# A change to a kernel

A Trainium2 kernel in raw Bass. Each change is traced through the code before it is run; then its result is given, and at the end why.

## The inputs

From the reference program:

~~~python
D_MODEL = 1024
BATCH = 1
SEQ = 256
DEPTH = 2
HEAD_DIM = 64
ROPE_DIM = HEAD_DIM // 4
ROPE_THETA = 500000.0
NORM_EPS = 1e-6
NEG = -1e30
BAND_BLOCK = 128
MAX_POS_OFFSET = 4096
NSA_HEADS = D_MODEL // HEAD_DIM
NSA_KV_HEADS = 4
NSA_GROUP = NSA_HEADS // NSA_KV_HEADS
CMP_BLOCK = 32
CMP_STRIDE = 16
CMP_HIDDEN = 4 * HEAD_DIM
SEL_BLOCK = 64
SEL_TOPN = 8
FORCE_SCORE = 1e4
WIN = 512
NSA_Q_CHUNK = 64
NSA_IN = NSA_HEADS * HEAD_DIM + 6 * NSA_KV_HEADS * HEAD_DIM + 3 * NSA_HEADS
DIL_PATTERNS = ((128, 1), (512, 4), (2048, 16))
N_DIL = len(DIL_PATTERNS)
DIL_HEADS = D_MODEL // HEAD_DIM
DIL_IN = N_DIL * 3 * DIL_HEADS * HEAD_DIM
D_FF = ((8 * D_MODEL + 3 * 256 - 1) // (3 * 256)) * 256
N_NSA_LAYERS = (DEPTH + 1) // 2
N_DIL_LAYERS = DEPTH // 2
kernel_name = 'hybrid_nsa_dilated_swiglu_trunk'
_drawn_inputs = setup_inputs
def setup_inputs(seed: int = 0) -> dict:
    key = jax.random.key(seed)
    ks = jax.random.split(key, 20)
    f32 = jnp.float32
    def nrm(k, shape, fan_in):
        return jax.random.normal(k, shape, f32) * (fan_in ** -0.5)
    def gain(k, shape):
        return 1.0 + 0.02 * jax.random.normal(k, shape, f32)
    nA, nB = N_NSA_LAYERS, N_DIL_LAYERS
    x = jax.random.normal(ks[0], (BATCH, SEQ, D_MODEL), f32)
    positions = (jax.random.randint(ks[1], (BATCH, 1), 0, MAX_POS_OFFSET, jnp.int32)
                 + jnp.arange(SEQ, dtype=jnp.int32)[None, :])
    return {
        'x': x,
        'positions': positions,
        'norm_mix_pre': gain(ks[2], (DEPTH, D_MODEL)),
        'norm_mix_post': gain(ks[3], (DEPTH, D_MODEL)),
        'norm_ffn_pre': gain(ks[4], (DEPTH, D_MODEL)),
        'norm_ffn_post': gain(ks[5], (DEPTH, D_MODEL)),
        'ffn_w_gu': nrm(ks[6], (DEPTH, D_MODEL, 2 * D_FF), D_MODEL),
        'ffn_w_down': nrm(ks[7], (DEPTH, D_FF, D_MODEL), D_FF),
        'nsa_w_in': nrm(ks[8], (nA, D_MODEL, NSA_IN), D_MODEL),
        'nsa_cmp_pos': 0.1 * jax.random.normal(ks[9], (nA, CMP_BLOCK, HEAD_DIM), f32),
        'nsa_cmp_wk1': nrm(ks[10], (nA, CMP_BLOCK * HEAD_DIM, CMP_HIDDEN), CMP_BLOCK * HEAD_DIM),
        'nsa_cmp_wk2': nrm(ks[11], (nA, CMP_HIDDEN, HEAD_DIM), CMP_HIDDEN),
        'nsa_cmp_wv1': nrm(ks[12], (nA, CMP_BLOCK * HEAD_DIM, CMP_HIDDEN), CMP_BLOCK * HEAD_DIM),
        'nsa_cmp_wv2': nrm(ks[13], (nA, CMP_HIDDEN, HEAD_DIM), CMP_HIDDEN),
        'nsa_w_o': nrm(ks[14], (nA, NSA_HEADS * HEAD_DIM, D_MODEL), NSA_HEADS * HEAD_DIM),
        'dil_w_in': nrm(ks[15], (nB, D_MODEL, DIL_IN), D_MODEL),
        'dil_w_o': nrm(ks[16], (nB, DIL_HEADS * HEAD_DIM, D_MODEL), DIL_HEADS * HEAD_DIM),
    }
def setup_inputs(seed=0):
    import zlib
    import numpy as np
    out = dict(_drawn_inputs(seed))
    spreads = {}
    factors = {'norm_ffn_post': 3.511}
    for name, (base, spread) in spreads.items():
        noise = np.random.default_rng([zlib.crc32(name.encode()), seed]).standard_normal(out[name].shape)
        drawn = base * np.exp(spread * noise) if base else spread * noise
        out[name] = __import__('jax').numpy.asarray(drawn.astype(out[name].dtype))
    for name, factor in factors.items():
        out[name] = (out[name] * factor).astype(out[name].dtype)
    return out
~~~

## The kernel

This version passes the check below. Parts that the changes do not touch are left out, as marked.

~~~python
from contextlib import ExitStack
import numpy as np
import concourse.bass as bass
from concourse import mybir
ALU = mybir.AluOpType
ACT = mybir.ActivationFunctionType
AX = mybir.AxisListType.X
F32 = mybir.dt.float32
# ... lines 9 to 14 stand in the diff
MT = S // P
KT = D // P
DH = 64
H = D // DH
HK = 4
G = H // HK
FF = 2816
FJ = FF // 256
EPS = 1e-6
NEG = -1e30
SCALE = DH ** -0.5
# ... lines 26 to 31 left out
RING = 7
# ... lines 33 to 39 left out
N_FFN0 = 16
FFN_PIECES = 3 * FJ
N_DIL = N_FFN0 + FFN_PIECES
N_DILO = N_DIL + 36
N_FFN1 = N_DILO + 4
N_END = N_FFN1 + FFN_PIECES
# ... lines 46 to 55 left out
        self.e, self.g, self.chunk, self.kind, self.pat, self.m, self.qk_no = e, g, chunk, kind, pat, m, qk_no
def dil_tiles():
    tiles, chunk, qk_no = [], 0, 0
    for g in range(DIL_G):
        kinds = dil_chunks(g)
        order = [(i, m) for i in range(len(kinds)) for m in range(MT)]
        if g == 0:
            order[1], order[2] = order[2], order[1]
        for i, m in order:
            kind, pat = kinds[i]
            tiles.append(Tile(len(tiles), g, chunk + i, kind, pat, m, qk_no if kind == QK else None))
# ... lines 67 to 72 stand in the diff
def pair_start(g, t):
    slots = [2 * x.e for x in TILES if x.g == g + 1]
    return slots[0] + 2 + (3 if len(slots) == 8 else 4) * t
def pairs_at(s, phase):
    return [(g, t) for g in range(DIL_G - 1) for t in range(4) if pair_start(g, t) + phase == s]
def value_phase(g, t):
    return 3 if t < 3 and pair_start(g, 1) - pair_start(g, 0) == 3 else 4
def values_at(s):
    return [(g, t) for g in range(DIL_G - 1) for t in range(4) if pair_start(g, t) + value_phase(g, t) == s]
class Piece:
    def __init__(self, n0):
        self.n0 = n0
# ... lines 85 to 87 left out
    def slot(self):
        return self.n0 % RING
    def loaded(self):
        return 16 * (self.n0 // RING + 1)
    @property
    def woven(self):
        if N_DIL <= self.n0 < N_DILO:
            return True
        for first in (N_FFN0, N_FFN1):
            k = self.n0 - first
# ... lines 98 to 105 left out
def view(t, off, dims, p0=0, n=P):
    width = int(np.prod(t.shape[1:]))
    return bass.AP(t, p0 * width + off, [[width, n]] + [list(d) for d in dims])
def build(nc, x, positions, norm_mix_pre, norm_mix_post, norm_ffn_pre, norm_ffn_post, ffn_w_gu,
# ... lines 110 to 112 left out
    with ctx:
        place = [(int(nc.sbuf_base) + 31) // 32 * 32]
        def sb(name, shape, dt=F32, at=None):
            size = int(np.prod(shape[1:])) * mybir.dt.size(dt)
            if at is None:
                at = place[0]
                place[0] = (at + size + 31) // 32 * 32
            assert at + size <= nc.sbuf_usable_end, name
            return nc.alloc_sbuf_tensor_at(name, shape, dt, offset=at)
# ... lines 122 to 126 left out
        w_hi = sb("w_hi", [P, RING, PIECE], F32R)
        w1_k = sb("w1_k", [P, RING, PIECE], at=at_hi)
        at_lo = zone(RING * PIECE * 4)
        w_lo = sb("w_lo", [P, RING, PIECE], F32R, at=at_lo)
        w_raw = sb("w_raw", [P, RING, PIECE], at=at_lo)
# ... lines 132 to 137 left out
        xt_hi, xt_lo = (sb(f"xt_{k}", [P, KT, S], F32R, at=at_xt + i * KT * S * 4) for i, k in enumerate(("hi", "lo")))
        xd_hi, xd_lo = (sb(f"xd_{k}", [P, KT, XT_PITCH], F32R, at=at_xt + i * KT * XT_PITCH * 4)
                        for i, k in enumerate(("hi", "lo")))
# ... lines 141 to 149 left out
        at_a = zone(45056)
        g_ffn = sb("g_ffn", [P, D], at=at_a + 12288)
        q_t = sb("q_t", [P, H // 2, S], at=at_a)
        gw_hi = sb("gw_hi", [P, KT, P], F32R, at=at_a)
        gw_lo = sb("gw_lo", [P, KT, P], F32R, at=at_a + 4096)
        gw_raw = sb("gw_raw", [P, KT, P], at=at_a + 12288)
        qu_t = sb("qu_t", [P, H // 4, S], at=at_a + 8192)
        tb = sb("tb", [P, 16, 2, HK, 16], at=at_a + 12288)
        probs_b = sb("probs_b", [P, 4, 512], at=at_a + 12288)
        k_both = sb("k_both", [P, 2, HK, S], at=at_a + 20480)
        v_nsa = sb("v_nsa", [P, 2, MT, HK * DH], at=at_a + 28672)
        vc_bd = sb("vc_bd", [P, 2, 2 * G * DH], at=at_a + 32768)
        pc_t = sb("pc_t", [P, 2 * MT, P], at=at_a + 36864)
        junk_nsa = [sb("junk_nsa0", [P, D], at=at_a + 8192), sb("junk_nsa1", [P, D], at=at_a + 40960)]
        stage_nsa = sb("stage_nsa", [P, MT, 512], at=at_a + 40960)
        qk_t = sb("qk_t", [P, 4, 4, S], at=at_a)
        v0 = sb("v0", [P, 2, MT, 4 * DH], at=at_a + 16384)
        v12 = sb("v12", [P, 3, MT, 2, 4 * DH], at=at_a + 20480)
        ot_hi_s = sb("ot_hi_s", [P, 6, S], F32R, at=at_a + 32768)
        ot_lo_s = sb("ot_lo_s", [P, 6, S], F32R, at=at_a + 38912)
# ... lines 170 to 175 stand in the diff
        st_lo = sb("st_lo", [P, 512], F32R, at=at_s + 2048)
        end_hi = sb("end_hi", [P, 512], F32R, at=at_s + 4096)
        end_lo = sb("end_lo", [P, 512], F32R, at=at_s + 6144)
        stage_rot = sb("stage_rot", [P, MT, 512], at=at_s)
        stage_dil = sb("stage_dil", [P, 2, 512], at=at_s)
        p_t2 = sb("p_t2", [P, 2, 512], at=at_s + 4096)
        mask_nsa = sb("mask_nsa", [P, 2 * P], BF16, at=at_s + 9216)
        mask_c = sb("mask_c", [P, MT, 16], at=at_s + 9728)
        valid_c = sb("valid_c", [P, MT, 16], at=at_s + 9856)
        cos2 = sb("cos2", [P, MT, ROT], at=at_s + 9984)
        sin2 = sb("sin2", [P, MT, ROT], at=at_s + 10112)
# ... lines 187 to 207 left out
        pos_i = sb("pos_i", [P, MT], I32, at=at_a + 8192)
        pos_f = sb("pos_f", [P, MT], at=at_a + 8256)
        ang = sb("ang", [P, MT, 8], at=at_a + 8320)
        turns = sb("turns", [P, MT, 8], at=at_a + 8448)
        half_pi = sb("half_pi", [P, MT, 8], at=at_a + 8576)
        rope_a = sb("rope_a", [P, 8, ROT], at=at_s + 8192)
        rope_b = sb("rope_b", [P, 8, ROT], at=at_s + 8704)
        ps = ctx.enter_context(nc.psum_tensor("ps", [P, 8, 512], F32))
        def bank(b, off=0, n=512):
            return ps[:, b, off:off + n]
        def xt_bank(b, m, half):
            return {0: 4 + 2 * m + half, 2: 4 + m + 2 * half}.get(b, 6 + half)
        def xt_views(b, m, half, kt, dst):
            b_xt = xt_bank(b, m, half)
            return bank(b_xt, P * (kt % 4), P), dst[:, kt, m * P:(m + 1) * P]
        def pair_nsa(s):
            return s // 8, s // 4 % 2, s % 4
        def probs_of_nsa(w):
# ... lines 226 to 235 stand in the diff
            return 8 * g + 2 * t, 8 * g + 2 * t + 1
        def qk_slot(g, pat):
            return (3 * g + pat) % 4
        OT_BANK, PT_BANK = 7, 6
        def score_bank(w):
            return 4 + w % 2
        def ot_home(kt):
            return (ot_hi_s, ot_lo_s, kt) if kt < 6 else (xt_hi, xt_lo, kt)
        def dil_unit(i):
            return i // 2, i % 2
        def ot_dst(g, lo, c, n):
# ... lines 247 to 253 left out
        def sem(name):
            return ctx.enter_context(nc.semaphore(name))
        raw_loaded = [[sem(f"raw_loaded{i}_{k}") for k in range(2)] for i in range(RING)]
        hi_ready, lo_ready, piece_used = sem("hi_ready"), sem("lo_ready"), sem("piece_used")
# ... lines 258 to 290 left out
        hid_sum, hid_exp, hid_ready = sem("hid_sum"), sem("hid_exp"), sem("hid_ready")
        kc_sum, kc_out, vc_out = sem("kc_sum"), sem("kc_out"), sem("vc_out")
        hid_psum, hid_out = sem("hid_psum"), sem("hid_out")
        sc_sum, sc_ready, pc_exp, pc_ready = sem("sc_sum"), sem("sc_ready"), sem("pc_exp"), sem("pc_ready")
        pct_psum, pct_out = sem("pct_psum"), sem("pct_out")
        scores = [sem(f"scores{i}") for i in range(2)]
        masked = [sem(f"masked{i}") for i in range(2)]
        expd = [sem(f"expd{i}") for i in range(2)]
        normed = [sem(f"normed{i}") for i in range(2)]
        pt_psum = [sem(f"pt_psum{i}") for i in range(2)]
        pt_out = [sem(f"pt_out{i}") for i in range(2)]
# ... lines 302 to 317 stand in the diff
                    sp.dma_start(view(w_raw, pc.slot * PIECE + c, dims), src)\
                      .then_inc(raw_loaded[pc.slot][k], 16)
            def chunk(n, w, c0, between=None):
                wv = w.rearrange("(k p) c -> p k c", p=P)
                for half in range(2):
                    if half and between:
                        between()
                    load(n + half, *[(wv[:, 4 * half + k:4 * half + k + 2, bass.ds(c0, 512)], 512 * k,
                                      [[512, 2], [1, 512]]) for k in (0, 2)])
            def x_load(m):
                sp.dma_start(h[:, m, :], x[0, m * P:(m + 1) * P, :]).then_inc(x_loaded[m], 16)
# ... lines 329 to 331 left out
            sp.dma_start(gw_raw[:, :, 0:48], nsa_w_in[0].rearrange("(k p) c -> p k c", p=P)[:, :, 2560:2608])\
              .then_inc(gw_loaded, 16)
            sp.dma_start(pos_i[:, :], bass.AP(positions.tensor, 0, [[1, P], [P, 2]]),
                         allow_slow_non_contiguous=True).then_inc(pos_loaded, 16)
            chunk(Piece(N_SEL), w_in, 1536)
            for dst, w in ((w2k[:, :, 0, :], nsa_cmp_wk2), (w2k[:, :, 1, :], nsa_cmp_wk2), (w2v[:, :, :], nsa_cmp_wv2)):
                sp.dma_start(dst, w[0].rearrange("(k p) d -> p k d", p=P)).then_inc(w2_loaded, 16)
            def cmp_w1(pc, half):
                sp.wait_ge(piece_used, pc.n0 - RING + 1)
                for k, (w, dst) in enumerate(((nsa_cmp_wk1, w1_k), (nsa_cmp_wv1, w_raw))):
                    wv = w[0].rearrange("(k p) c -> p k c", p=P)
                    sp.dma_start(view(dst, pc.slot * PIECE, [[256, 8], [1, 256]]),
                                 wv[:, 8 * half:8 * half + 8, :]).then_inc(raw_loaded[pc.slot][k], 16)
# ... lines 345 to 352 left out
            def ffn_loads(n0, layer):
                gu = ffn_w_gu[layer].rearrange("(k p) (s c) -> p k s c", p=P, s=2)
                dn = ffn_w_down[layer].rearrange("(k p) c -> p k c", p=P)
                def gu_load(pc, j):
                    for half in range(2):
                        load(pc + half, *[(gu[:, 4 * half:4 * half + 4, s, bass.ds(j * 256, 256)], 256 * s,
                                           [[512, 4], [1, 256]]) for s in range(2)])
                def dn_load(pc, j):
                    load(pc, *[(dn[:, bass.ds(j * 2 + k, 1), :], D * k, [[D, 1], [1, D]]) for k in range(2)])
                def step(pc, j):
                    gu_load(pc, j)
                    dn_load(pc + 2, j - 1)
                gu_load(Piece(n0), 0)
                step(Piece(n0 + 2), 1)
                for it in range((FJ - 3) // 2):
                    for s in range(2):
                        step(Piece(n0 + 5 + 6 * it + 3 * s), it * 2 + (2 + s))
                step(Piece(n0 + 3 * FJ - 4), FJ - 1)
                dn_load(Piece(n0 + FFN_PIECES - 1), FJ - 1)
            out_proj(N_NSAO, nsa_w_o)
            ffn_loads(N_FFN0, 0)
            wv_dil = dil_w_in[0].rearrange("(k p) c -> p k c", p=P)
            def dil_chunk(n, cols):
                for half in range(2):
                    load(Piece(n + half), *[(wv_dil[:, 4 * half:4 * half + 4, c:c + 256], 256 * k,
                                             [[512, 4], [1, 256]]) for k, c in enumerate(cols)])
            n = N_DIL
            for g in range(DIL_G):
                for kind, pat in dil_chunks(g):
                    c = g * 4 * DH
                    dil_chunk(n, {QK: (3 * D * pat + c, 3 * D * pat + D + c),
                                  V01: (2 * D + c, 5 * D + c),
                                  V2: (8 * D + c, 8 * D + c + 4 * DH)}[kind])
# ... lines 386 to 391 stand in the diff
                sp.dma_start(out[0].rearrange("(p m) c -> m p c", m=MT)[m, :, half * 512:(half + 1) * 512],
                             h[:, m, half * 512:(half + 1) * 512]).then_inc(out_stored, 16)
            sp.wait_ge(out_stored, 16 * 2 * MT)
        @block.gpsimd
        def _(pool):
            done = [0]
            def link(ins):
                done[0] += 1
                ins.then_inc(pool_step, 1)
                pool.wait_ge(pool_step, done[0])
# ... lines 402 to 427 left out
            def post_gain(b, w, layer):
                pool.dma_start((g_post, g_ffn)[b == 2][:, :], bass.AP(w.tensor, layer * D, [[0, P], [1, D]]))\
# ... lines 430 to 444 left out
                link(pool.affine_select(out=p1, in_=p1, compare_op=ALU.is_ge, fill=-NEG,
                                        base=0, pattern=[[-1, 64]], channel_multiplier=1))
                link(pool.memset(p2, -NEG))
                for d in range(0, 64, 4):
                    link(pool.affine_select(out=p2, in_=p2, compare_op=ALU.not_equal, fill=0.0,
                                            base=cls - 1 - d, pattern=[[-1, 64]], channel_multiplier=1))
                    if cls == 0:
                        last = mask_dil[rows, 0, DIL_N - 1:DIL_N]
                        link(pool.affine_select(out=last, in_=last, compare_op=ALU.not_equal, fill=0.0,
                                                base=-d, pattern=[[-1, 1]], channel_multiplier=1))
# ... lines 455 to 460 stand in the diff
                    post_gain(b + 1, *nexts[b])
                else:
                    pool.wait_ge(h_ready[2][0], MT)
                    pool.dma_start(h_rows.rearrange("(m p) c -> p m c", m=MT), h[:, :, :]).then_inc(h_saved, 16)
                    pool.wait_ge(h_saved, 16)
                    pool.wait_ge(xt_psum[2], 2 * MT)
                    pool.wait_ge(sq_h[2], MT)
# ... lines 468 to 473 stand in the diff
                if isinstance(n, int):
                    n = Piece(n)
                if n.n0 >= N_END:
                    return
                for k in halves:
                    act.wait_ge(raw_loaded[n.slot][k], n.loaded())
                    if k == 0 and n.woven:
                        act.wait_ge(raw_loaded[n.slot][1], n.loaded())
                    c = 1024 * k
                    act.activation(w_hi[:, n.slot, c:c + 1024], w_raw[:, n.slot, c:c + 1024], ACT.Copy)\
                       .then_inc(hi_ready, 1)
            def xt_out(b, m, half, gain):
                act.wait_ge(xt_psum[b], 2 * m + half + 1)
                for k in range(4):
                    kt = 4 * half + k
                    src, dst = xt_views(b, m, half, kt, xd_hi if b == 2 else xt_hi)
                    ins = act.activation(dst, src, ACT.Copy, scale=g_t[:, 8 * gain + kt:8 * gain + kt + 1])
                ins.then_inc(xt_hi_ready[b], 1)
            squares = []
            def square(b, src, total, done, value):
# ... lines 494 to 496 left out
                squares.append((done, value))
                dst = tmp[:, k % 2, :] if b == 0 else junk_nsa[k % 2][:, :] if b == 1 else junk[:, k % 2, :]
                act.activation(dst[:, 0:src.shape[-1]], src, ACT.Square,
                               accum_out=ssq[:, total:total + 1]).then_inc(done, 1)
# ... lines 501 to 509 left out
            act.activation(rs[:, MT:MT + 1], ident[:, 0:1], ACT.Copy)
# ... lines 511 to 524 left out
            act.activation(gw_hi[:, :, :], gw_raw[:, :, :], ACT.Copy).then_inc(gw_hi_ready, 1)
            ev = [0]
            def proj_evac(dsts):
# ... lines 528 to 532 left out
                for dst, src in dsts(m):
                    ins = act.activation(dst, src, ACT.Copy, scale=rs[:, m:m + 1])
# ... lines 535 to 540 left out
            def turn_evac(parts):
                act.wait_ge(turned[0], tv[0] + 1)
                for dst, src, *scale in parts:
                    ins = act.activation(dst, src, ACT.Copy, scale=scale[0] if scale else 1.0)
# ... lines 545 to 557 left out
            def pair_k(m, b):
                act.wait_ge(turned[0], m + 1)
                act.activation(view(pair, m * P, [[S, 4], [1, P]], n=64),
                               view(ps, b * 512, [[P, 4], [1, P]], n=64), ACT.Copy)
                lo = 1 if m == 0 else 0
                act.activation(view(pair, m * P - 1 + lo, [[S, 4], [1, P - lo]], p0=64, n=64),
                               view(ps, b * 512 + lo, [[P, 4], [1, P - lo]], p0=64, n=64), ACT.Copy)\
# ... lines 565 to 573 left out
            act.activation(gates_t[:, :], ps[0:48, 3, 0:256], ACT.Copy).then_inc(gate_copied, 1)
# ... lines 575 to 577 left out
            for m in range(MT):
                ins = act.activation(gates[:, m, :], bank(3, 256 + 48 * m, 48), ACT.Copy,
# ... lines 580 to 597 left out
            def cmp_turned(r):
                act.wait_ge(pct_psum, r + 1)
                act.activation(pc_t[:, 2 * r:2 * r + 2, :], view(ps, (2 + r) * 512, [[P, 2], [1, P]]), ACT.Copy)\
# ... lines 601 to 604 left out
            def kc_blocks():
                act.wait_ge(kc_sum, 1)
                act.wait_ge(masks_ready, 4)
                for r0 in (0, 64):
                    ins = act.activation(view(kc_bd, r0 // 4, [[32, HK], [1, 16]], p0=r0, n=64),
                                         view(ps, 3 * 512, [[16, HK], [1, 16]], p0=r0, n=64), ACT.Copy)
# ... lines 611 to 628 left out
            def pt_out_nsa(k):
                act.wait_ge(pt_psum[0], k + 1)
                act.activation(p_t2[:, k % 2, :], bank(PT_BANK), ACT.Copy).then_inc(pt_out[0], 1)
            def ot_hi_nsa(g, j0=0, j1=4):
                r, cols = g // 2, slice(g % 2 * P, g % 2 * P + P)
                act.wait_ge(pv_done[0], g + 1 + (j0 > 0))
                act.activation(xt_hi[:, 4 * r + j0:4 * r + j1, cols], quads(OT_BANK)[:, j0:j1, :], ACT.Copy)\
# ... lines 636 to 688 left out
            attend(13, between=lambda: cmp_turned(1))
            split(16, (0,))
            ot_hi_nsa(2)
            attend(14, both_turns=True)
            split(16, (1,))
            attend(15)
            split(17, (0,))
            def post_squares(b, m, halves=(0, 1)):
                for half in halves:
                    act.wait_ge((acc_half, acc_done)[half][b], m + 1)
                    square(b, bank(2 * m + half), MT + 2 * m + half, sq_post[b], 2 * m + half + 1)
# ... lines 700 to 713 stand in the diff
                    silu_step(j, 0)
# ... lines 715 to 723 stand in the diff
                silu_step(0, 0)
                xt_out(b, 1, 0, gain)
                xt_out(b, 1, 1, gain)
                ht_out(0, 0)
                silu_step(1, 0)
                h_squares(b, 1)
                split(Piece(n0 + 5))
                act.wait_ge(rs_ready[b], 2)
                silu_step(0, 1)
                ht_out(1, 0)
                split(Piece(n0 + 6))
                ht_out(0, 1)
                silu_step(1, 1)
                split(Piece(n0 + 7))
                for it in range((FJ - 3) // 2):
                    for s in range(2):
                        step(it * 2 + (2 + s), Piece(n0 + 8 + 6 * it + 3 * s))
                j, nx = FJ - 1, Piece(n0 + 3 * FJ - 1)
                split(nx)
                ht_out(j - 1, 1)
# ... lines 744 to 746 left out
                ht_out(j, 0)
# ... lines 748 to 751 left out
                ht_out(j, 1)
                if layer == 0:
# ... lines 754 to 774 left out
            ffn(0, N_FFN0)
            def dil_evac(x):
                act.wait_ge(proj_done[1], x.e + 1)
                b = x.e % 2
                if x.kind == QK:
                    if x.e in (0, 2):
                        act.wait_ge(rs_ready[2], x.m + 1)
                    ins = act.activation(stage_dil[:, x.qk_no % 2, :], bank(b), ACT.Copy, scale=rs[:, x.m:x.m + 1])
                elif x.kind == V01:
                    if x.g == 0 and x.m == 0:
                        act.wait_ge(rs_perm_ready, 2)
                    ins = act.activation(v0[:, x.g % 2, x.m, :], bank(b, 0, 256), ACT.Copy,
                                         scale=rs_perm[:, x.m:x.m + 1])
                    if x.g % 2 == 0:
                        for cls in range(2):
                            ins = act.activation(v12[:, x.g % 3, x.m, cls, :], bank(b, 256, 256), ACT.Copy,
                                                 scale=rs_v[:, 0, cls, x.m:x.m + 1])
                else:
                    for cls in range(2):
                        ins = act.activation(v12[:, (x.g + 1) % 3, x.m, cls, :], bank(b, 256, 256), ACT.Copy,
                                             scale=rs_v[:, 1, cls, x.m:x.m + 1])
                ins.then_inc(proj_out[1], 1)
            def dil_turn_out(x):
# ... lines 798 to 802 left out
                for hp in range(2):
                    act.activation(view(qk_t, at + hp * S + 32 * x.m, [[P, 2], [64, 2], [1, 32]]),
                                   view(ps, src + P * hp, [[1, 2], [2, 2], [4, 32]]), ACT.Copy, scale=-SCALE)
                at, src = at + 2 * S, src + 2 * P
                if x.pat == 2 and x.m == 0:
                    act.activation(view(qk_t, at + P - 1, [[S, 2], [P, 2], [1, 1]]),
                                   view(ps, src, [[P, 2], [1, 2], [2, 1]]), ACT.Copy)
                    ins = act.activation(view(qk_t, at, [[S, 2], [P, 2], [1, 63]]),
                                         view(ps, src + 2, [[P, 2], [1, 2], [2, 63]]), ACT.Copy)
                else:
                    ins = act.activation(view(qk_t, at + x.m * 64 - (x.pat == 2), [[S, 2], [P, 2], [1, 64]]),
                                         view(ps, src, [[P, 2], [1, 2], [2, 64]]), ACT.Copy)
                ins.then_inc(turn_out[1], 1)
            def dil_pt_out(w):
                act.wait_ge(pt_psum[1], w + 1)
                act.activation(p_t2[:, w % 2, 0:DIL_N], bank(PT_BANK, 0, DIL_N), ACT.Copy).then_inc(pt_out[1], 1)
            def dil_ot_hi(g, c=0, n=S):
                act.wait_ge(pv_done[1], g + 1 + c // P)
                act.activation(ot_dst(g, 0, c, n), ot_src(c, n), ACT.Copy).then_inc(ot_hi[1], 1)
# ... lines 822 to 900 left out
            ffn(1, N_FFN1)
        @block.vector
        def _(dve):
            done = [0]
            def link(ins):
                done[0] += 1
                ins.then_inc(dve_step, 1)
                dve.wait_ge(dve_step, done[0])
            def split(n, halves=(0, 1)):
                if isinstance(n, int):
                    n = Piece(n)
                if n.n0 >= N_END:
                    return
                for k in halves:
                    dve.wait_ge(hi_ready, n.halves(k + 1))
                    c = 1024 * k
                    dve.tensor_tensor(w_lo[:, n.slot, c:c + 1024], w_raw[:, n.slot, c:c + 1024],
                                      w_hi[:, n.slot, c:c + 1024].bitcast(F32), ALU.subtract)\
# ... lines 919 to 951 left out
            def xt_lo_out(b, m, half, gain):
                dve.wait_ge(xt_hi_ready[b], 2 * m + half + 1)
                for k in range(4):
                    kt = 4 * half + k
                    src, dst = xt_views(b, m, half, kt, xd_lo if b == 2 else xt_lo)
                    _, hi = xt_views(b, m, half, kt, xd_hi if b == 2 else xt_hi)
                    ins = dve.scalar_tensor_tensor(dst, src, g_t[:, 8 * gain + kt:8 * gain + kt + 1],
                                                   hi.bitcast(F32), ALU.mult, ALU.subtract)
# ... lines 960 to 989 left out
            dve.tensor_tensor(gw_lo[:, :, :], gw_raw[:, :, :], gw_hi[:, :, :].bitcast(F32), ALU.subtract)\
# ... lines 991 to 996 left out
            link(dve.tensor_scalar(turns[:, :, :], ang[:, :, :], 1.0 / TWO_PI, MAGIC, ALU.mult, ALU.add))
            link(dve.tensor_scalar(turns[:, :, :], turns[:, :, :], MAGIC, None, ALU.subtract))
            c1 = 6.28125
            c2 = float(np.floor((TWO_PI - c1) * 2.0 ** 21) / 2.0 ** 21)
            for c in (c1, c2, TWO_PI - c1 - c2):
                link(dve.scalar_tensor_tensor(ang[:, :, :], turns[:, :, :], -c, ang[:, :, :],
# ... lines 1003 to 1064 left out
            def cmp_scores(r):
# ... lines 1066 to 1070 left out
                dve.tensor_tensor(p, p, view(mx_c, 8 * r, [[H, MT], [1, 8], [0, 16]]), ALU.subtract)\
# ... lines 1072 to 1111 left out
            def ot_lo_nsa(g, j0=0, j1=4):
                r, cols = g // 2, slice(g % 2 * P, g % 2 * P + P)
                dve.wait_ge(ot_hi[0], g + 1 + (j0 > 0))
                dve.tensor_tensor(xt_lo[:, 4 * r + j0:4 * r + j1, cols],
                                  bank(OT_BANK).rearrange("p (a t) -> p a t", a=4)[:, j0:j1, :],
                                  xt_hi[:, 4 * r + j0:4 * r + j1, cols].bitcast(F32), ALU.subtract)\
# ... lines 1118 to 1185 left out
            def add_post(b, m, between=None, next_h=None):
# ... lines 1187 to 1192 left out
                    dve.wait_ge(sq_h[next_h], 1)
                    rsqrt_two(sums, ssq[:, 0:1], view(rs, 2 * MT - 1, [[1 - 2 * MT, 2]]))\
                        .then_inc(rs_ready[next_h], 1)
                    dve.wait_ge(rs_ready[next_h], 1)
                dve.scalar_tensor_tensor(h[:, m, 0:512], tmp[:, m, 0:512], rs[:, MT + m:MT + m + 1],
                                         h[:, m, 0:512], ALU.mult, ALU.add).then_inc(h_ready[b][0], 1)
                if between:
                    between()
                link(dve.scalar_tensor_tensor(tmp[:, m, 512:D], bank(2 * m + 1), rs[:, MT + m:MT + m + 1],
                                              gain_of(b)[:, 512:D], ALU.mult, ALU.mult))
                dve.tensor_tensor(h[:, m, 512:D], h[:, m, 512:D], tmp[:, m, 512:D], ALU.add)\
# ... lines 1204 to 1218 stand in the diff
                    hs_step(j, 0)
# ... lines 1220 to 1228 stand in the diff
                xt_lo_out(b, 1, 1, gain)
                ht_out(0, 0)
                hs_step(1, 0)
                split(Piece(n0 + 4))
                h_rs(b, 1)
                split(Piece(n0 + 5))
                hs_step(0, 1)
                ht_out(1, 0)
                split(Piece(n0 + 6))
                ht_out(0, 1)
                hs_step(1, 1)
                split(Piece(n0 + 7))
                for it in range((FJ - 3) // 2):
                    for s in range(2):
                        step(it * 2 + (2 + s), Piece(n0 + 8 + 6 * it + 3 * s))
                j, nx = FJ - 1, Piece(n0 + 3 * FJ - 1)
                split(nx)
                ht_out(j - 1, 1)
# ... lines 1247 to 1249 left out
                ht_out(j, 0)
                split(nx + 2, (0,))
                gain_post(2 + 2 * layer, 0)
                add_post(2 + 2 * layer, 0)
                split(nx + 2, (1,))
                hs_step(j, 1)
                ht_out(j, 1)
                if layer == 0:
                    xt_lo_out(2, 0, 0, 1)
                    xt_lo_out(2, 0, 1, 1)
                gain_post(2 + 2 * layer, 1)
                add_post(2 + 2 * layer, 1, next_h=2 if layer == 0 else None)
                split(n0 + FFN_PIECES + 2)
                if layer == 0:
# ... lines 1264 to 1279 left out
            ffn(0, N_FFN0)
# ... lines 1281 to 1315 left out
            def dil_ot_lo(g, c=0, n=S):
                dve.wait_ge(ot_hi[1], g + 1 + c // P)
                dve.tensor_tensor(ot_dst(g, 1, c, n), ot_src(c, n), ot_dst(g, 0, c, n).bitcast(F32), ALU.subtract)\
# ... lines 1319 to 1401 left out
            ffn(1, N_FFN1)
        @block.tensor
        def _(pe):
            owed = [0]
            def mm(o, s, m, start, stop, **kw):
                ins = pe.matmul(o, s, m, start=start, stop=stop, **kw)
                if owed[0]:
                    owed[0] -= 1
                    ins.then_inc(piece_used, 1)
                    return None
                return ins
            def turn(b, k, src, n=P):
                ins = pe.transpose(ps[0:n, b, P * k:P * k + P], src, ident[:, 0:P])
                if owed[0]:
                    owed[0] -= 1
                    ins.then_inc(piece_used, 1)
# ... lines 1418 to 1423 left out
            def gemm(b, m, pc, first, last, done=None, mid=None, need=None, cols=None, half_done=None,
                     hi=xt_hi, lo=xt_lo):
                for half in range(2):
                    if half and mid:
                        mid()
                    if need:
                        need(half)
                    p = pc + half
                    for u in range(4):
                        if first and u % 2 == 0:
                            pe.wait_ge(lo_ready, p.halves(u // 2 + 1))
                        kt, c = 4 * half + u, 512 * u
                        at = cols or slice(m * P, (m + 1) * P)
                        ins = three(bank(b), hi[:, kt, at], lo[:, kt, at],
                                    w_hi[:, p.slot, c:c + 512], w_lo[:, p.slot, c:c + 512],
                                    kt == 0, kt == KT - 1)
                    if half == 0:
                        if last:
                            ins.then_inc(piece_used, 1)
                    elif done is not None or half_done is not None:
                        ins.then_inc(half_done if done is None else done, 1)
                        owed[0] = int(last)
                    elif last:
                        ins.then_inc(piece_used, 1)
# ... lines 1448 to 1469 left out
            def nsa_gemm(e, n, mid=None):
# ... lines 1471 to 1473 left out
                need = (lambda half: pe.wait_ge(xt_ready[0], 2 * m + half + 1)) if e < 2 else None
                gemm(m, m, Piece(n), m == 0, m == 1, done=proj_done[0], need=need,
                     mid=mid)
# ... lines 1477 to 1493 left out
            def compress():
                for kt in range(16):
# ... lines 1496 to 1499 left out
                    for kv, w1 in enumerate((w1_k, w_raw)):
# ... lines 1501 to 1555 left out
            def q_part(e, kts):
                n, m = (N_Q0, N_Q1)[e // 8], e % 2
                for kt in kts:
# ... lines 1559 to 1572 left out
                    elif m and kt == 3:
                        ins.then_inc(piece_used, 1)
# ... lines 1575 to 1648 left out
            def o_part(b, n, m, c, kts, need):
                for kt in kts:
# ... lines 1651 to 1653 left out
                    hi, lo, at = need(m, kt)
                    cols = slice(m * P, (m + 1) * P)
                    ins = three(bank(2 * m + c), hi[:, at, cols], lo[:, at, cols],
# ... lines 1657 to 1661 left out
                    elif (m, c, kt) == (1, 0, 3):
                        ins.then_inc(piece_used, 1)
            def o_nsa(m, c, *kts):
                def need(m, kt):
# ... lines 1666 to 1674 left out
                o_part(1, N_NSAO, m, c, kts, need)
# ... lines 1676 to 1791 left out
            compressed_nsa(3, (3,))
            o_nsa(1, 0, 4, 5, 6)
            o_nsa(1, 1, 4)
            turn_h0(1, 0)
            o_nsa(1, 0, 7)
            o_nsa(1, 1, 5)
            turn_h0(1, 1)
            o_nsa(1, 1, 6, 7)
            def turn_h2(m, half):
                pe.wait_ge(h_ready[2][half], m + 1)
                xt_turn(2, m, half, h)
# ... lines 1803 to 1817 stand in the diff
                        k, n = (i % 2, i // 2) if last else (i // 2, i % 2)
                        c = k * D + 512 * n
                        cols = slice(k * S + m * P, k * S + (m + 1) * P)
                        if i == 2 and mid:
                            mid()
                        ins = three(bank(2 * m + n), s_hi[:, cols], s_lo[:, cols],
                                    w_hi[:, pc.slot, c:c + 512], w_lo[:, pc.slot, c:c + 512],
                                    first and k == 0, last and k == 1)
                        if last and i == 1:
# ... lines 1827 to 1842 stand in the diff
                def turn_h():
                    for half in range(2):
                        pe.wait_ge(h_ready[b][half], 2)
                        pe.wait_ge(xt_ready[b], 1 + half)
                        xt_turn(b, 1, half, h)
                gu(0, 0, Piece(n0), need=need(0))
                gu(1, 0, Piece(n0 + 2), mid=turn_h)
                pe.wait_ge(xt_ready[b], 3)
                ht_turn(0, 0)
                gu(0, 1, Piece(n0), need=need(1))
                down(0, 0, Piece(n0 + 4), first=True)
                ht_turn(1, 0)
                gu(1, 1, Piece(n0 + 2), mid=lambda: ht_turn(0, 1))
                down(0, 1, Piece(n0 + 4), first=True)
                assert owed[0] == 0
                for it in range((FJ - 3) // 2):
# ... lines 1859 to 1867 stand in the diff
                    turn_h2(0, 0)
                    turn_h2(0, 1)
                down(j, 1, end, last=True)
                owed[0] = 1
            ffn(0, N_FFN0)
            def turn_rs():
                pe.wait_ge(rs_ready[2], 2)
                for m in range(MT):
                    for par in range(2):
                        ins = pe.matmul(ps[64 * m:64 * m + 64, 7, par:par + 1],
# ... lines 1878 to 1883 left out
            def dil_gemm(x, mid, need=None):
# ... lines 1885 to 1890 left out
                gemm(x.e % 2, x.m, Piece(N_DIL + 2 * x.chunk), x.m == 0, x.m == 1, done=proj_done[1],
                     cols={QK: None, V01: slice(x.m, S, 2), V2: slice(x.m + 2, S + 2, 2)}[x.kind],
                     need=need, mid=mid, hi=xd_hi, lo=xd_lo)
# ... lines 1894 to 1905 left out
            def dil_scores(g, t):
# ... lines 1907 to 1909 left out
                for odd, w in enumerate(ws):
                    j = 2 * hp + odd
                    mm(bank(score_bank(w), 0, S), head(g, 0, 0, j, m * P, P), head(g, 0, 1, j, 0, S), True, True)
                for pat in (1, 2):
                    for cls in range(2):
                        for odd, w in enumerate(ws):
# ... lines 1916 to 1928 left out
            def dil_pv(g, t):
# ... lines 1930 to 1934 left out
                for mk in range(MT):
                    for odd, w in enumerate(ws):
# ... lines 1937 to 1939 left out
                for cls in range(2):
                    for odd, w in enumerate(ws):
# ... lines 1942 to 1961 left out
            def need(m):
                return lambda half: pe.wait_ge(xt_ready[2], 2 * m + half + 1)
            def between(e):
                def mid():
# ... lines 1966 to 1968 left out
                return mid
            dil_gemm(TILES[0], None, need=need(0))
# ... lines 1971 to 1974 left out
            dil_gemm(TILES[2], None, need=need(1))
# ... lines 1976 to 1986 left out
            def o_dil(m, c, kts):
                def need(m, kt):
# ... lines 1989 to 1991 left out
                o_part(3, n, m, c, kts, need)
# ... lines 1993 to 2032 left out
            ffn(1, N_FFN1)
# ... lines 2034 to 2050 left out
~~~

## The check

Each version is built for the chip and then run in the instruction-level simulator with its race detector on. The run must end, and the outputs must be finite and agree with the reference within bounds. A version can fail by a data race, a semaphore race, a deadlock, NaN or inf, wrong values, a read of memory that it has not written, or a refusal by the build. The simulator fills memory that was never written with NaN and refuses most reads of bytes that still belong to an earlier tile. The race detector takes semaphore waits and drains, with what follows from them, as order. Queue order serves between TensorE's matmuls and transposes, except in the row-tile case below; on another engine it does not order a compute instruction's write after an earlier compute instruction's read, whatever the distance. It also counts as data races, when nothing orders them, two engines on one PSUM bank and 32-partition quadrant, reads included; two matmuls from different row tiles of one tiling mode into one bank and quadrant; and two Pool instructions in which different Q7 cores both read or both write the same 16 partitions, the cores being counted from each operand's start partition. A wait on an engine's compute instruction covers its earlier compute instructions. Most reads of SBUF or PSUM bytes last written under another tensor's name are refused, padding included.

## Change 1, to the kernel above

~~~diff
--- before.py
+++ after.py
@@ -9,6 +9,7 @@
 F32R = mybir.dt.float32r
 BF16 = mybir.dt.bfloat16
 I32 = mybir.dt.int32
+U16 = mybir.dt.uint16
 P = 128
 D = 1024
 S = 256
@@ -67,6 +68,9 @@
             qk_no += kind == QK
         chunk += len(kinds)
     return tiles
+XBAR = range(2, FJ - 1)
+def xbar_no(layer, j, m):
+    return MT * (len(XBAR) * layer + j - XBAR[0]) + m
 TILES = dil_tiles()
 LAST_E = len(TILES)
 N_TURNS = sum(x.kind == QK for x in TILES)
@@ -170,6 +174,11 @@
         silu = sb("silu", [P, MT, 256], at=at_a)
         hs = sb("hs", [P, MT, 256], at=at_a + 2048)
         junk = sb("junk", [P, 2, D], at=at_a + 4096)
+        hs_16 = sb("hs_16", [P, MT, 512], U16, at=at_a + 2048)
+        planes = sb("planes", [P, 2, MT, 512], U16, at=at_a + 16384)
+        planes_t = sb("planes_t", [P, 2, MT, 4, P], U16, at=at_a + 20480)
+        ht = sb("ht", [P, 2, MT, 256], at=at_a + 24576)
+        ht_16 = sb("ht_16", [P, 2, MT, 512], U16, at=at_a + 24576)
         h_rows = nc.dram_tensor("h_rows", (S, D), F32, kind="Internal").ap()
         at_s = zone(10240)
         st_hi = sb("st_hi", [P, 512], F32R, at=at_s)
@@ -226,10 +235,16 @@
             return (probs if w % 8 < 4 else probs_b), w % 4
         def turns_nsa(s):
             return (0, 4, 12, 16, 24)[s // 4] + s % 4 * (1 + s // 4 % 2)
-        def ffn_order(j, m):
-            return 2 * m + j if isinstance(j, int) and j < 2 else j * 2 + m
+        def turn_no(layer, j, m):
+            return 6 * layer + (2 * m + j if j < 2 else 4 + m)
+        def ffn_order(layer, j, m):
+            return 2 * FJ * layer + (2 * m + j if j < 2 else j * 2 + m)
         def st_of(j):
             return (end_hi, end_lo) if isinstance(j, int) and j == FJ - 1 else (st_hi, st_lo)
+        def ht_from(j, m):
+            if j in XBAR:
+                return ht[:, j % 2, m, :].rearrange("p (a t) -> p a t", a=2)
+            return bank(6 + m, 0, 256).rearrange("p (a t) -> p a t", a=2)
         def gu_bank(j, m):
             return 4 + (j if isinstance(j, int) and j < 2 else m)
         def pair_units(g, t):
@@ -302,16 +317,30 @@
         pv_done = [sem(f"pv_done{i}") for i in range(2)]
         ot_hi = [sem(f"ot_hi{i}") for i in range(2)]
         ot_ready = [sem(f"ot_ready{i}") for i in range(2)]
-        gu_done = [sem(f"gu_done{l}") for l in range(2)]
-        silu_done = [sem(f"silu_done{l}") for l in range(2)]
-        hs_ready = [sem(f"hs_ready{l}") for l in range(2)]
-        ht_psum = [sem(f"ht_psum{l}") for l in range(2)]
-        ht_hi = [sem(f"ht_hi{l}") for l in range(2)]
-        ht_ready = [sem(f"ht_ready{l}") for l in range(2)]
+        gu_done = sem("gu_done")
+        silu_done = sem("silu_done")
+        hs_ready = sem("hs_ready")
+        planes_ready, ht_merged, down_first = sem("planes_ready"), sem("ht_merged"), sem("down_first")
+        planes_turned = [sem(f"planes_turned{m}") for m in range(MT)]
+        ht_psum = sem("ht_psum")
+        ht_hi = sem("ht_hi")
+        ht_ready = sem("ht_ready")
         block = ctx.enter_context(nc.Block())
         @block.sync
         def _(sp):
+            def turn_planes(layer, j, m):
+                sp.wait_ge(planes_ready, xbar_no(layer, j, m) + 1)
+                sp.dma_start_transpose(planes_t[:, j % 2, m, :, :], planes[:, j % 2, m, :])\
+                  .then_inc(planes_turned[m], 16)
+            def turns_before(n):
+                for layer, first in enumerate((N_FFN0, N_FFN1)):
+                    for j in XBAR:
+                        if n == first + 3 * j + 6:
+                            turn_planes(layer, j, 0)
+                        if n == first + 3 * j + 8:
+                            turn_planes(layer, j, 1)
             def load(pc, *parts):
+                turns_before(pc.n0)
                 for k, (src, c, dims) in enumerate(parts):
                     if pc.n0 >= RING and k == 0:
                         sp.wait_ge(piece_used, pc.n0 - RING + 1)
@@ -386,6 +415,8 @@
                     n += 2
             out_proj(N_DILO, dil_w_o)
             ffn_loads(N_FFN1, 1)
+            for n in range(N_END, N_END + RING):
+                turns_before(n)
             for q in range(2 * MT):
                 m, half = q // 2, q % 2
                 sp.wait_ge(h_ready[4][half], m + 1)
@@ -455,6 +486,18 @@
             link(pool.tensor_copy(mask_dil[:, 1, 256:DIL_N], mask_dil[:, 0, 256:DIL_N]))
             pool.sem_inc(dilmask_ready, 1)
             nexts = {1: (norm_ffn_post, 0), 2: (norm_mix_post, 1), 3: (norm_ffn_post, 1)}
+            def turn_hidden(layer):
+                for j in XBAR:
+                    for m in range(MT):
+                        at = (j % 2 * MT + m) * 512
+                        pool.wait_ge(hs_ready, ffn_order(layer, j, m) + 1)
+                        pool.tensor_copy(view(planes, at, [[256, 2], [1, 256]]), view(hs_16, m * 512, [[1, 2], [2, 256]]))\
+                            .then_inc(planes_ready, 1)
+                        pool.wait_ge(planes_turned[m], 8 * (xbar_no(layer, j, 0) + 2))
+                        if j - 2 >= XBAR[0]:
+                            pool.wait_ge(ht_ready, ffn_order(layer, j - 2, m) + 1)
+                        pool.tensor_copy(view(ht_16, at, [[1, 2], [2, 256]]), view(planes_t, at, [[256, 2], [1, 256]]))\
+                            .then_inc(ht_merged, 1)
             for b in range(1, 4):
                 pool.wait_ge(h_ready[b][1], MT)
                 if b != 2:
@@ -468,6 +511,8 @@
                     pool.dma_start(h[:, :, :], h_rows.rearrange("(p m) c -> p m c", m=MT)).then_inc(h_permuted, 16)
                     pool.wait_ge(proj_done[1], LAST_E)
                     post_gain(b + 1, *nexts[b])
+                if b != 2:
+                    turn_hidden(b // 2)
         @block.scalar
         def _(act):
             def split(n, halves=(0, 1)):
@@ -700,14 +745,20 @@
             def ffn(layer, n0):
                 b = 1 + 2 * layer
                 def silu_step(j, m):
-                    act.wait_ge(gu_done[layer], ffn_order(j, m) + 1)
+                    act.wait_ge(gu_done, ffn_order(layer, j, m) + 1)
                     act.activation(silu[:, m, :], bank(gu_bank(j, m), 0, 256), ACT.Silu, scale=rs[:, m:m + 1])\
-                       .then_inc(silu_done[layer], 1)
+                       .then_inc(silu_done, 1)
                 def ht_out(j, m):
-                    act.wait_ge(ht_psum[layer], ffn_order(j, m) + 1)
-                    act.activation(view(st_of(j)[0], m * P, [[S, 2], [1, P]]),
-                                   bank(6 + m, 0, 256).rearrange("p (a t) -> p a t", a=2), ACT.Copy)\
-                       .then_inc(ht_hi[layer], 1)
+                    if j in XBAR:
+                        act.wait_ge(ht_merged, xbar_no(layer, j, m) + 1)
+                        if m == 0:
+                            act.wait_ge(down_first, (FJ - 1) * layer + j)
+                        else:
+                            act.wait_ge(piece_used, n0 + 3 * j + 2)
+                    else:
+                        act.wait_ge(ht_psum, turn_no(layer, j, m) + 1)
+                    act.activation(view(st_of(j)[0], m * P, [[S, 2], [1, P]]), ht_from(j, m), ACT.Copy)\
+                       .then_inc(ht_hi, 1)
                 def step(j, nx):
                     split(nx)
                     split(nx + 1, (0,))
@@ -715,9 +766,9 @@
                     split(nx + 1, (1,))
                     split(nx + 2, (0,))
                     ht_out(j - 1, 1)
-                    ht_out(j, 0)
                     split(nx + 2, (1,))
                     silu_step(j, 1)
+                    ht_out(j, 0)
                 gain = 2 + layer
                 split(Piece(n0 + 4))
                 act.wait_ge(rs_ready[b], 1)
@@ -1204,15 +1255,16 @@
                    .then_inc(h_ready[b][1], 1)
             def ffn(layer, n0):
                 def hs_step(j, m):
-                    dve.wait_ge(silu_done[layer], ffn_order(j, m) + 1)
+                    if j - 1 in XBAR:
+                        dve.wait_ge(planes_ready, xbar_no(layer, j - 1, m) + 1)
+                    dve.wait_ge(silu_done, ffn_order(layer, j, m) + 1)
                     dve.scalar_tensor_tensor(hs[:, m, :], bank(gu_bank(j, m), 256, 256), rs[:, m:m + 1],
-                                             silu[:, m, :], ALU.mult, ALU.mult).then_inc(hs_ready[layer], 1)
+                                             silu[:, m, :], ALU.mult, ALU.mult).then_inc(hs_ready, 1)
                 def ht_out(j, m):
-                    dve.wait_ge(ht_hi[layer], ffn_order(j, m) + 1)
+                    dve.wait_ge(ht_hi, ffn_order(layer, j, m) + 1)
                     hi = view(st_of(j)[0], m * P, [[S, 2], [1, P]])
-                    dve.tensor_tensor(view(st_of(j)[1], m * P, [[S, 2], [1, P]]),
-                                      bank(6 + m, 0, 256).rearrange("p (a t) -> p a t", a=2),
-                                      hi.bitcast(F32), ALU.subtract).then_inc(ht_ready[layer], 1)
+                    dve.tensor_tensor(view(st_of(j)[1], m * P, [[S, 2], [1, P]]), ht_from(j, m),
+                                      hi.bitcast(F32), ALU.subtract).then_inc(ht_ready, 1)
                 def step(j, nx):
                     split(nx)
                     split(nx + 1, (0,))
@@ -1220,9 +1272,9 @@
                     split(nx + 1, (1,))
                     split(nx + 2, (0,))
                     ht_out(j - 1, 1)
-                    ht_out(j, 0)
                     split(nx + 2, (1,))
                     hs_step(j, 1)
+                    ht_out(j, 0)
                 b, gain = 1 + 2 * layer, 2 + layer
                 hs_step(0, 0)
                 xt_lo_out(b, 1, 0, gain)
@@ -1803,15 +1855,15 @@
             def ffn(layer, n0):
                 b = 1 + 2 * layer
                 def gu(j, m, pc, mid=None, need=None):
-                    gemm(gu_bank(j, m), m, pc, m == 0, m == 1, done=gu_done[layer], mid=mid, need=need)
+                    gemm(gu_bank(j, m), m, pc, m == 0, m == 1, done=gu_done, mid=mid, need=need)
                 def ht_turn(j, m):
-                    pe.wait_ge(hs_ready[layer], ffn_order(j, m) + 1)
+                    pe.wait_ge(hs_ready, ffn_order(layer, j, m) + 1)
                     for k in range(2):
                         ins = turn(6 + m, k, hs[:, m, P * k:P * k + P])
-                    ins.then_inc(ht_psum[layer], 1)
+                    ins.then_inc(ht_psum, 1)
                 def down(j, m, pc, first=False, last=False, mid=None):
                     s_hi, s_lo = st_of(j)
-                    pe.wait_ge(ht_ready[layer], ffn_order(j, m) + 1)
+                    pe.wait_ge(ht_ready, ffn_order(layer, j, m) + 1)
                     if m == 0:
                         pe.wait_ge(lo_ready, pc.halves(2))
                     for i in range(4):
@@ -1827,16 +1879,14 @@
                             ins.then_inc(acc_half[b + 1], 1)
                     if last:
                         ins.then_inc(acc_done[b + 1], 1)
-                    elif m == 1:
-                        ins.then_inc(piece_used, 1)
+                    else:
+                        ins.then_inc((down_first, piece_used)[m], 1)
                 def step(j, pc):
-                    def turns():
-                        ht_turn(j - 1, 1)
-                        ht_turn(j, 0)
+                    pe.wait_ge(hs_ready, ffn_order(layer, j - 1, 0) + 1)
                     gu(j, 0, pc)
                     down(j - 1, 0, pc + 2)
-                    pe.wait_ge(hs_ready[layer], ffn_order(j - 1, 1) + 1)
-                    gu(j, 1, pc, mid=turns)
+                    pe.wait_ge(hs_ready, ffn_order(layer, j - 1, 1) + 1)
+                    gu(j, 1, pc, mid=(lambda: ht_turn(1, 1)) if j == 2 else None)
                     down(j - 1, 1, pc + 2)
                 def need(m):
                     return lambda half: pe.wait_ge(xt_ready[b], 2 * m + half + 1)
@@ -1859,9 +1909,11 @@
                     for s in range(2):
                         step(it * 2 + (2 + s), Piece(n0 + 5 + 6 * it + 3 * s))
                 j, pc, end = FJ - 1, Piece(n0 + 3 * FJ - 4), Piece(n0 + FFN_PIECES - 1)
-                gu(j, 0, pc, mid=lambda: ht_turn(j - 1, 1))
+                pe.wait_ge(hs_ready, ffn_order(layer, j - 1, 0) + 1)
+                gu(j, 0, pc)
                 down(j - 1, 0, pc + 2, mid=lambda: ht_turn(j, 0))
                 down(j, 0, end, last=True)
+                pe.wait_ge(hs_ready, ffn_order(layer, j - 1, 1) + 1)
                 gu(j, 1, pc)
                 down(j - 1, 1, pc + 2, mid=lambda: ht_turn(j, 1))
                 if layer == 0:
~~~

### Trace

1. The diff, in order.
- `U16` dtype; `XBAR = range(2, FJ - 1)`, with FJ = 11 gives j = 2..9; `xbar_no` = 2*(8*layer + j - 2) + m.
- New tensors: `hs_16` (at_a+2048, the bytes of `hs`), `planes` (16384..20480), `planes_t` (20480..24576), `ht` and `ht_16` (both 24576..28672).
- `turn_no`, layered `ffn_order`, `ht_from`.
- FFN semaphores merged over layers; `planes_ready`, `ht_merged`, `down_first`, `planes_turned[m]` added.
- SP: `turn_planes`, hooked into `load` and into a tail loop.
- Pool: `turn_hidden` after the post gains of b = 1 and 3.
- ACT and DVE: `ht_out` has an XBAR branch and moves to the end of `step`; `hs_step` gains a wait on `planes_ready`.
- PE: `turns` is removed from `step`; waits on `hs_ready` precede `gu`; `down_first` is added.

2. Counts. `turn_no` gives (0,0)=0, (1,0)=1, (0,1)=2, (1,1)=3, (10,0)=4, (10,1)=5, which is PE's order of `ht_turn`, six per layer. `ffn_order` gives 0,1,2,3 for j<2 and then 2j+m, 22 per layer. DVE issues `ht_out` as (0,0),(1,0),(0,1),(1,1),(2,0),(2,1),..., so `ht_ready` counts agree.
`planes_turned[m]` gains 16 per transpose. The wait is `8 * (xbar_no(layer, j, 0) + 2)`: j=2 gives 16, j=3 gives 32, layer 0 j=9 gives 128, layer 1 j=2 gives 144. Each is the full count for that transfer, and Pool waits for each m before the next copy into the same m, so two transfers of one m are not in flight together.

3. Can `st_hi` be overwritten while PE still reads it? For m=0 ACT waits `down_first >= 10*layer + j`; down(0,0)..down(j-1,0) give j increments, and ten per layer because j=10 is `last`. For m=1 it waits `piece_used >= n0 + 3*j + 2`; down(j-1) uses piece n0+3j+1, so at j=2 the count n0+8 covers n0+7. For j=1 the transposes into banks 6 and 7 follow down(0,m) on PE, and j=10 uses `end_hi`. Those two waits close it.

4. Removed PE turns and their waits. gu(2,0) writes bank 4, last read by hs(0,1), order 2. The new wait there asks only for 2, but `ht_turn(0, 1)` inside gu(1,1) has already waited for 3. gu(2,1) writes bank 4 too, since `gu_bank(2, 1)` = 4 + m = 5 needs checking: j=2 is not below 2, so m=1 gives bank 5, last read by hs(1,1); the wait for 4 covers it. gu(3,0) waits for hs(2,0), and gu(10,1) for hs(9,1). Since DVE's hs reads silu, the same waits protect `silu` through `gu_done`.

5. `hs` reuse. hs_step(2,0) follows DVE's `ht_out(1, 0)`, hence PE's turn of (1,0); hs_step(2,1) follows ht_out(1,1). For j=3..10, `planes_ready >= xbar_no(layer, j-1, m)+1` orders the overwrite after the Pool copy that reads `hs`. At j=10, m=1 in layer 0 that is 16. No race remains there.

6. `planes` and `planes_t` reuse. Copy (j,m) into `planes[j%2]` comes after Pool's wait on transpose j-2. Transpose (j,m) waits on `planes_ready` from Pool's copy (j,m), and that wait covers Pool's earlier merge of j-2. Merge (j,m) waits `ht_ready` for j-2, which covers both readers of `ht`. At layer 1, j=2 and 3, Pool has passed `h_ready[3][1]`, after the dilated work on these bytes. Both Pool operands start at partition 0 over all partitions, so each core stays in its own 16.

7. Do SP's waits deadlock? The turn of (j,0) precedes load first+3j+6, the turn of (j,1) precedes first+3j+8. At j=2, SP has issued loads through offset 11 when it waits for hs(2,0), which needs gu(2,0) (offsets 5,6) and ACT and DVE splits through 8 and half of 9. For (2,1), loads through 13 were issued; load 13 needs piece 6 used, whose increment is owed by the first matmul of down(1,1). That needs ht_out(1,1), a PE turn not tied to SP. At j=5, load 22 needs piece 15 and down(4,1), hence `ht_merged` of (4,1); its transpose was issued before load 20. ACT's ht_out(j,0) needs splits only through 3j+4, already loaded. At the end, (9,0) lands at 16+33 = 49 = N_DIL, which is loaded; in layer 1 the tail loop over `N_END` issues both. No cycle shows.

8. Layout. `view(hs_16, m * 512, [[1, 2], [2, 256]])` puts low halves in plane columns 0..255 and high halves in 256..511. Blocks of 128 transpose to four blocks, and the merge writes `ht[p, 128a+t] = hs[t, 128a+p]`, the layout PE's turns gave. The Trainium skill's "DMA: Bandwidth & Descriptors" page asks for HWDGE issue, an SBUF destination, 2-byte data and partitions in sixteens; SP with 128 x 512 two-byte elements meets these, and uint16 through fp32 is exact. SP is the only transposing stream printed. Whether the builder takes this output shape rests outside the printed lines.

9. Who writes the bytes of each new name before its first read? `planes` is written by Pool as `planes` and read as `planes`. `planes_t` is written by the DMA and read under that name. `hs_16` has no writer at all: the bytes at at_a+2048..6144 are written by DVE in `scalar_tensor_tensor(hs[:, m, :], ...)`, under the name `hs`. The first Pool copy, layer 0, j=2, m=0, reads `view(hs_16, 0, ...)`. The two names come from separate `alloc_sbuf_tensor_at` calls at one offset. The check refuses most reads of bytes last written under another tensor's name.
Does a line rewrite those bytes as `hs_16`? None does, and `view` passes the tensor it is given, so the operand carries `hs_16`. Elsewhere the kernel reinterprets with `.bitcast(F32)`, which keeps the name.

10. The same occurs on the other side: Pool writes `ht_16`, while `ht_from` reads `ht[:, j % 2, m, :]` on ACT and DVE, and `ht` is never written. That is met second.

11. Weighing. Synchronisation, counts and layout close. The read of `hs_16` over bytes written as `hs` is certain on every schedule and comes before any transpose is issued; the `ht` read would follow. The forecast is a refused read of another tensor's bytes at the first `turn_hidden` copy. What could undo it is a checker that treats exact aliases as one memory, against its stated rule.

Verdict before the run: it reads memory that it has not written, or goes out of bounds (chance of passing: 10 in 100).

### Result

The version read memory that it had not written, or went out of bounds.

~~~text
RuntimeError: Attempt to read data for sbuf tensor hs_16_93 (id: 50) accessed memory that's potentially conflicting with
  - hs_91 (line 125, 
~~~

## Trying a fix

Steps 9 and 10 found this. The message's tensor `hs_16_93` is the source of Pool's first copy; the conflicting `hs_91` is the name DVE writes. The rest is cut. The second alias, `ht_16` written and `ht` read, needs the same cure: halfword views of the owning tensors.

~~~diff
--- before.py
+++ after.py
@@ -175,9 +175,7 @@
         hs = sb("hs", [P, MT, 256], at=at_a + 2048)
         junk = sb("junk", [P, 2, D], at=at_a + 4096)
-        hs_16 = sb("hs_16", [P, MT, 512], U16, at=at_a + 2048)
         planes = sb("planes", [P, 2, MT, 512], U16, at=at_a + 16384)
         planes_t = sb("planes_t", [P, 2, MT, 4, P], U16, at=at_a + 20480)
         ht = sb("ht", [P, 2, MT, 256], at=at_a + 24576)
-        ht_16 = sb("ht_16", [P, 2, MT, 512], U16, at=at_a + 24576)
         h_rows = nc.dram_tensor("h_rows", (S, D), F32, kind="Internal").ap()
         at_s = zone(10240)
@@ -492,10 +490,12 @@
                         at = (j % 2 * MT + m) * 512
                         pool.wait_ge(hs_ready, ffn_order(layer, j, m) + 1)
-                        pool.tensor_copy(view(planes, at, [[256, 2], [1, 256]]), view(hs_16, m * 512, [[1, 2], [2, 256]]))\
+                        pool.tensor_copy(view(planes, at, [[256, 2], [1, 256]]),
+                                         hs[:, m, :].bitcast(U16).rearrange("p (t s) -> p s t", s=2))\
                             .then_inc(planes_ready, 1)
                         pool.wait_ge(planes_turned[m], 8 * (xbar_no(layer, j, 0) + 2))
                         if j - 2 >= XBAR[0]:
                             pool.wait_ge(ht_ready, ffn_order(layer, j - 2, m) + 1)
-                        pool.tensor_copy(view(ht_16, at, [[1, 2], [2, 256]]), view(planes_t, at, [[256, 2], [1, 256]]))\
+                        pool.tensor_copy(ht[:, j % 2, m, :].bitcast(U16).rearrange("p (t s) -> p s t", s=2),
+                                         view(planes_t, at, [[256, 2], [1, 256]]))\
                             .then_inc(ht_merged, 1)
             for b in range(1, 4):
~~~

Pool now reads `hs` and writes `ht` under the names the other engines use, with the same halves: 256 words become 512 halfwords, split by parity. Both alias names are gone, and waits and addresses stay. The new risk is that `.bitcast(U16)` narrows the element, while every printed bitcast keeps its size. The transpose's output shape, never reached before, is the second risk. A pass is somewhat more likely than not. Chance of passing: 66 in 100.

The patched version passed the check.

The run confirms that the patched version builds and passes in the simulator; it was not run on a chip. It tested both copies together, so neither copy's change is proven alone, and it shows that the narrowing bitcast is accepted. The patch meets the checker's naming rule while the program moves the same bytes at the same addresses after the same waits, so only the check is quieted. No part of the change or overlap is given up.

## Why change 1 failed

The deciding rule comes from the check's statement: bytes count as written under the name of their last writer. Before the change PE turned `hs` under its own name, and ACT and DVE read the result from `bank(6 + m, 0, 256)`, so no alias was needed. By the code, a chip would read the same SBUF bytes after the same `hs_ready` wait, so only the checker objects; this was not run on a chip.

The trace in hindsight. The forecast was right, and by the real cause: step 9 decided it, and the message confirms the pair.

Step 9 is false in "the bytes at at_a+2048..6144": `hs` takes 2 * 256 * 4 = 2048 bytes, so the range is 2048..4096, and `junk` begins at 4096. Step 4 is false in "gu(2,1) writes bank 4 too": `gu_bank(2, 1)` is 5, as its own sentence then finds. Step 1 gives DVE's `ht_out` an XBAR branch that only ACT's `ht_out` has; DVE's reads through `ht_from`, which makes the choice. In `step`, only the call `ht_out(j, 0)` moves.

Step 10's second fault stands in the code, but the failing run stopped before it; the patched version does not have it. Step 8 left open whether the builder takes the transpose's output shape. The patched version keeps that call and passes, which settles it for build and simulator only.

To carry over. When a change adds a tensor over bytes that another tensor also uses, whatever the dtypes, check for each read that the last write of its bytes was under the name that the read uses. Look at reads under the new name after writes under the old one, and the reverse. Under this checker, equal addresses and a correct semaphore wait do not make most reads under another name legal, while a bitcast of the written tensor keeps its name and meets the rule.
